# A change to a kernel

A Trainium2 kernel in raw Bass. Each change is traced through the code before it is run; then its result is given, and at the end why.

## The inputs

From the reference program:

~~~python
D_MODEL = 1024
BATCH = 1
SEQ = 512
DEPTH = 2
DEC_BATCH = 1
DEC_SEQ = 1024
PAST_LEN = 128
HEAD_DIM = 64
GRID_W = 64
Q_BLOCK = 128
ROT_DIM = HEAD_DIM // 4
ROPE_THETA = 500000.0
AXIAL_THETA = 10000.0
A_PATTERNS = ((128, 1), (512, 4), (2048, 16))
A_HEADS_PER_GROUP = 4
A_GROUPS = len(A_PATTERNS)
A_WIDTH = A_GROUPS * A_HEADS_PER_GROUP * HEAD_DIM
A_OUT = A_HEADS_PER_GROUP * HEAD_DIM
B_Q_HEADS = 12
B_KV_HEADS = 4
B_Q_WIDTH = B_Q_HEADS * HEAD_DIM
B_KV_WIDTH = B_KV_HEADS * HEAD_DIM
AB_IN = 3 * A_WIDTH + B_Q_WIDTH + 2 * B_KV_WIDTH
AB_OUT = A_OUT + B_Q_WIDTH
C_Q_HEADS = 16
C_KV_HEADS = 4
C_RADIUS = 128
C_Q_WIDTH = C_Q_HEADS * HEAD_DIM
C_KV_WIDTH = C_KV_HEADS * HEAD_DIM
C_IN = C_Q_WIDTH + 2 * C_KV_WIDTH
N_EXPERTS = 16
EXPERT_FF = 1024
CAPACITY_FACTOR = 2
N_EVEN = (DEPTH + 1) // 2
N_ODD = DEPTH // 2
NEG_INF = -1e30
EPS = 1e-6
kernel_name = "hybrid_dilated_axial_sink_ec_encoder"
_drawn_inputs = setup_inputs
def setup_inputs(seed: int = 0) -> dict:
    key = jax.random.key(seed)
    ks = jax.random.split(key, 20)
    f32 = jnp.float32
    def nrm(k, shape, scale):
        return jax.random.normal(k, shape, f32) * scale
    def gain(k, shape):
        return 1.0 + 0.05 * jax.random.normal(k, shape, f32)
    return {
        "x_prompt": nrm(ks[0], (BATCH, SEQ, D_MODEL), 1.0),
        "x_sample": nrm(ks[1], (DEC_BATCH, DEC_SEQ, D_MODEL), 1.0),
        "norm_mix": gain(ks[2], (DEPTH, D_MODEL)),
        "norm_ffn": gain(ks[3], (DEPTH, D_MODEL)),
        "w_in_ab": nrm(ks[4], (N_EVEN, D_MODEL, AB_IN), D_MODEL ** -0.5),
        "qn_a": gain(ks[5], (N_EVEN, A_GROUPS, HEAD_DIM)),
        "kn_a": gain(ks[6], (N_EVEN, A_GROUPS, HEAD_DIM)),
        "qn_b": gain(ks[7], (N_EVEN, HEAD_DIM)),
        "kn_b": gain(ks[8], (N_EVEN, HEAD_DIM)),
        "w_out_ab": nrm(ks[9], (N_EVEN, AB_OUT, D_MODEL), AB_OUT ** -0.5),
        "w_in_c": nrm(ks[10], (N_ODD, D_MODEL, C_IN), D_MODEL ** -0.5),
        "qn_c": gain(ks[11], (N_ODD, HEAD_DIM)),
        "kn_c": gain(ks[12], (N_ODD, HEAD_DIM)),
        "sink_c": nrm(ks[13], (N_ODD, C_Q_HEADS), 0.5),
        "w_out_c": nrm(ks[14], (N_ODD, C_Q_WIDTH, D_MODEL), C_Q_WIDTH ** -0.5),
        "w_router": nrm(ks[15], (DEPTH, D_MODEL, N_EXPERTS), D_MODEL ** -0.5),
        "w_gate": nrm(ks[16], (DEPTH, N_EXPERTS, D_MODEL, EXPERT_FF), D_MODEL ** -0.5),
        "w_up": nrm(ks[17], (DEPTH, N_EXPERTS, D_MODEL, EXPERT_FF), D_MODEL ** -0.5),
        "w_down": nrm(ks[18], (DEPTH, N_EXPERTS, EXPERT_FF, D_MODEL), EXPERT_FF ** -0.5),
    }
def setup_inputs(seed=0):
    import zlib
    import numpy as np
    out = dict(_drawn_inputs(seed))
    spreads = {}
    factors = {'norm_mix': 2.91,
     'qn_a': 5.127,
     'kn_a': 5.827,
     'qn_b': 5.88,
     'kn_b': 5.768,
     'qn_c': 5.93,
     'kn_c': 6.644,
     'sink_c': 8.0}
    for name, (base, spread) in spreads.items():
        noise = np.random.default_rng([zlib.crc32(name.encode()), seed]).standard_normal(out[name].shape)
        drawn = base * np.exp(spread * noise) if base else spread * noise
        out[name] = __import__('jax').numpy.asarray(drawn.astype(out[name].dtype))
    for name, factor in factors.items():
        out[name] = (out[name] * factor).astype(out[name].dtype)
    return out
~~~

## The kernel

This version passes the check below. Parts that the changes do not touch are left out, as marked.

~~~python
from contextlib import ExitStack
import numpy as np
import concourse.bass as bass
from concourse import mybir
F32 = mybir.dt.float32
F32R = mybir.dt.float32r
U32 = mybir.dt.uint32
ALU = mybir.AluOpType
ACT = mybir.ActivationFunctionType
AX = mybir.AxisListType
P = 128
SEQ, DEC_SEQ = 512, 1024
TOK = SEQ + DEC_SEQ
NT = TOK // P
PT = SEQ // P
D = 1024
KD = D // P
HD = 64
# ... lines 19 to 21 left out
NE, FF = 16, 1024
CAP_P, CAP_S = 2 * SEQ // NE, 2 * DEC_SEQ // NE
CAP = CAP_P + CAP_S
EPS = 1e-6
SCALE = HD ** -0.5
REC = HD + 2
BLK = 4
WQ = 4
# ... lines 30 to 40 left out
def rope_tables():
    part = []
# ... lines 43 to 45 left out
    part = np.stack(part).transpose(2, 0, 1, 3, 4)
# ... lines 47 to 59 left out
class Phase:
    def __init__(self, nc, state):
        self.nc, self.state = nc, state
        self.mem, self.sems, self.names = ExitStack(), ExitStack(), []
        state["n"] += 1
    def sb(self, name, shape, dt=F32):
        return self.mem.enter_context(self.nc.sbuf_tensor(f"{name}_{self.state['n']}", shape, dt))
    def psum(self, name, shape):
        return self.mem.enter_context(self.nc.psum_tensor(f"{name}_{self.state['n']}", shape, F32))
    def sem(self, name):
        s = self.sems.enter_context(self.nc.semaphore(f"{name}_{self.state['n']}"))
        self.names.append(s)
        return s
    def pool_dma_sem(self, name):
        return self.state["kept"].enter_context(self.nc.semaphore(f"{name}_{self.state['n']}"))
# ... lines 75 to 81 left out
        self.state["stack"], self.state["old"] = self.sems, self.names
class Chain:
    def __init__(self, eng, sem, base=0):
        self.eng, self.sem, self.base, self.n = eng, sem, base, 0
    def link(self, ins):
        ins.then_inc(self.sem, 1)
        self.n += 1
        self.eng.wait_ge(self.sem, self.base + self.n)
def wait_alone(eng, sem, value, tally):
    eng.wait_ge(sem, value)
    eng.sem_inc(tally, 1)
def spread(ap, axis, n):
    ap = ap.unsqueeze(axis)
    shape = list(ap.shape)
    shape[axis] = n
    return ap.broadcast_to(shape)
# ... lines 98 to 133 left out
def token_rows(rows, t, kind):
    g = t >= PT
    stride, first, n, u = STRIDES[kind][g], SEQ * g, (SEQ, DEC_SEQ)[g], t - PT * g
    r, part = divmod(u, n // stride // P)
    return rows[first:first + n].rearrange("(i r) c -> r i c", r=stride)[r, part * P:(part + 1) * P]
RING, LAG, HELD = 6, 5, 4
NC_MAX = 6 * HD
LEAST = -3.0e38
class Work:
# ... lines 143 to 178 left out
        for half in range(2):
# ... lines 180 to 211 left out
    def dense_order(self):
# ... lines 213 to 215 left out
        for i in range(self.N):
            us = [("U", i * per + x) for x in range(per)]
            tiles = [("P", i * NT + t) for t in range(PT + 2 if i == 0 else PT, NT)]
# ... lines 219 to 221 left out
            for x, tile in enumerate(tiles):
                at = [(j + 1) * free // len(tiles) for j in range(len(tiles))]
# ... lines 224 to 268 left out
        last_in, self.before = {}, {}
# ... lines 270 to 292 left out
def attention_phase(nc, state, name, steps, hT, roots, x_rows, norm_gain, identity, masks, mask0, table, sink=None,
                    ring=None, loaded=None, split=False, follow=None, w_out=None):
    ph = Phase(nc, state)
# ... lines 296 to 309 left out
    KW = KD // WQ
# ... lines 311 to 314 left out
    XH = {"b": 4, "a": 2, "c": 3}[name]
# ... lines 316 to 324 left out
    wh, wl, raw, ident, ring0 = ring["high"], ring["low"], ring["raw"], ring["ident"], ring["first"]
# ... lines 326 to 329 left out
    half = ph.sb("half", [P, nh])
# ... lines 331 to 334 left out
    ss = ph.sb("ss", [P, 2, nh])
    ms = ph.sb("ms", [P, 2, nh])
    rstd = ph.sb("rstd", [P, 2, nh])
# ... lines 338 to 364 left out
    const_in, ident_in, gn_in = ph.sem("const_in"), ph.sem("ident_in"), ph.sem("gn_in")
    w_in = [ph.sem(f"w_in{x}") for x in range(RING)]
    x_in = [ph.sem(f"x_in{x}") for x in range(XH)]
# ... lines 368 to 371 left out
    summed, gained, crossed = ph.sem("summed"), ph.sem("gained"), ph.sem("crossed")
    rstd_ready, normed, turned = ph.sem("rstd_ready"), ph.sem("normed"), ph.sem("turned")
# ... lines 374 to 377 left out
    dve_order, pool_order, sink_ready = ph.sem("dve_order"), ph.sem("pool_order"), ph.sem("sink_ready")
    half_ready, tally = ph.sem("half_ready"), ph.sem("tally")
# ... lines 380 to 383 left out
    def cols(q):
# ... lines 385 to 401 left out
    with nc.Block() as block:
# ... lines 403 to 459 left out
        def _(pool):
            chain = Chain(pool, pool_order)
            pool.memset(half[:, :], -0.5).then_inc(half_ready, 1)
            pool.wait_ge(half_ready, 1)
            def token_root(n):
                i, t = work.norms[n]
                b, at = n % 2, (slice(None), order_of[i], slice(t, t + 1))
# ... lines 467 to 472 left out
            def head_roots(p):
# ... lines 474 to 482 left out
                for a in range(S1):
                    for f in range(2):
                        c0, c1 = (2 * a + f) * R1, (2 * a + 1 - f) * R1
                        ins = pool.tensor_tensor(qx[:, b, :, c0:c0 + R1], x[:, :, c1:c1 + R1],
# ... lines 487 to 502 left out
        def _(act):
# ... lines 504 to 543 left out
            def exponentials(u):
# ... lines 545 to 552 left out
                for c, (h, t, k0, nk, mask) in enumerate(segs):
                    x = off + c
                    ins = act.activation(prob[:, u % 2, c * KC:c * KC + nk * P], psS[:, u % 2, c * 512:c * 512 + nk * P],
                                         ACT.Exp, bias=nbias[:, g % 4, x:x + 1], scale=SCALE,
                                         accum_out=den[:, g % 4, x:x + 1])
# ... lines 558 to 606 left out
        def _(dve):
            chain = Chain(dve, dve_order)
# ... lines 609 to 613 left out
            def weight_low(q):
                dve.wait_ge(w_high, q - skip + 1)
                for k in range(KW):
                    ins = dve.scalar_tensor_tensor(wl[:, spot_of(q), k, 0:cols(q)], raw_quarter(q)[:, k],
# ... lines 618 to 632 left out
            def rotate(p):
# ... lines 634 to 636 left out
                dve.wait_ge(gained, p + 1)
# ... lines 638 to 640 left out
            def scale(p):
                b = p % 2
                dve.wait_ge(rstd_ready, p + 1)
# ... lines 644 to 653 left out
            def low(p):
                ps, tc = room_of("T", p), tile_cols(p)
                dve.wait_ge(high_out, p + 1)
                ne, no = pairs + single, pairs
                blk = ps[:, 0:ne * P].rearrange("p (a c) -> p a c", c=P)
                dve.tensor_tensor(qT[HD:P, 0:nq:2, tc], blk[0:HD], qT[0:HD, 0:nq:2, tc].bitcast(F32), ALU.subtract)
                dve.tensor_tensor(qT[0:HD, 1:nq:2, tc], blk[HD:P, 0:no], qT[HD:P, 1:nq:2, tc].bitcast(F32), ALU.subtract)
                dve.tensor_tensor(kT[:, :, 1, tc], ps[:, kblk:TC].rearrange("p (h c) -> p h c", c=P),
                                  kT[:, :, 0, tc].bitcast(F32), ALU.subtract).then_inc(low_out, 1)
            def maximum(u):
# ... lines 664 to 672 left out
                else:
                    at = segs[0][4] - mask0
# ... lines 675 to 679 left out
                if sink is None:
                    dve.tensor_scalar(nbias[:, r, hs], nmax[:, r, hs], -SCALE, None, ALU.mult).then_inc(max_ready, 1)
                else:
# ... lines 683 to 685 left out
                    dve.tensor_tensor(sbias[:, r, hs], nbias[:, r, hs], sinks[:, h0:h0 + 2], ALU.add).then_inc(max_ready, 1)
            def output(g):
# ... lines 688 to 709 left out
                else:
                    out = osb[:, p % OR:p % OR + ns, h] if dense else osb[:, p % OR]
                    ins = dve.tensor_tensor(out, o, spread(rden[:, r, 0:ns], 2, HD), ALU.mult)
# ... lines 713 to 719 left out
            def copies(u):
                for k in range(len(units[u][2])):
                    if not work.by_act(u, k):
# ... lines 723 to 726 left out
                        dve.tensor_copy(pT[:, slot, at:at + w], room_of("R", u, k)[:, 0:w]).then_inc(pT_dve, 1)
# ... lines 728 to 757 left out
        def _(pe):
# ... lines 759 to 772 left out
            def turn_x(n, h):
                x = 2 * n + h
                pe.wait_ge(x_in[x % XH], 16 * (x // XH) + 16)
# ... lines 776 to 779 left out
            def project(p, half):
# ... lines 781 to 784 left out
                if n:
                    pe.wait_ge(x_low, 2 * n[-1] + half + 1)
# ... lines 787 to 826 left out
            def weigh(g):
# ... lines 828 to 830 left out
                for u in groups[g]:
                    segs = units[u][1]
                    for k, blocks in enumerate(units[u][2]):
                        copied(u, k)
                        slot, at = work.spot(u, k)
# ... lines 836 to 857 left out
ORDER = list(range(PT, NT)) + list(range(PT))
AFF_ROWS = 112
EARLY = 8
def choose(dve, chain, best, at, aff, rows, columns):
    for c in columns:
        e8 = slice(8 * c, 8 * c + 8)
# ... lines 864 to 870 stand in the diff
    ph.sb("w_room", [P, WQ, KW, D])
# ... lines 872 to 878 stand in the diff
    xb = ph.sb("xb", [P, 2, D])
    yb = ph.sb("yb", [P, 2, D])
    hb = ph.sb("hb", [P, 2, D])
# ... lines 882 to 890 stand in the diff
        nmin, rw = ph.sb("nmin", [P, 4]), ph.sb("rw", [P, 4, 3])
        re, rd, rs = ph.sb("re", [P, 4, 3]), ph.sb("rd", [P, 4, 3]), ph.sb("rs", [P, 4])
        ri, rn = ph.sb("ri", [P, 4]), ph.sb("rn", [P, 4, 3])
        rp = ph.sb("rp", [P, 4, 3, HD])
    ps_t = ph.psum("ps_t", [P, KD, P])
    ps_y = ph.psum("ps_y", [P, D])
    ps_h = ph.psum("ps_h", [P, KD, P])
    ps_l = ph.psum("ps_l", [P, 512])
    ps_a = ph.psum("ps_a", [P, 512])
    const_in, w_split, high_w = ph.sem("const_in"), ph.sem("w_split"), ph.sem("high_w")
    o_in, x_in = [ph.sem("o_in0"), ph.sem("o_in1")], [ph.sem("x_in0"), ph.sem("x_in1")]
# ... lines 902 to 916 stand in the diff
        return [n] if 0 <= n < NT else []
    def aff_place(n):
        t = ORDER[n]
        row, t = (0, t) if t < PT else (64 + 32 * ((t - PT) // PT), (t - PT) % PT)
        return aff[row:row + NE, t * P:(t + 1) * P]
    with nc.Block() as block:
        @block.sync
        def _(sp):
            def load_o(n):
                b = n % 2
                if n >= 2:
                    sp.wait_ge(turned, n - 1)
                if ME:
                    sp.dma_start(rec[:, b].rearrange("p s j c -> p s (j c)"),
                                 arec.rearrange("s (t p) c -> t p s c", p=P)[ORDER[n]]).then_inc(o_in[b], 16)
                for rows, c in o_parts:
                    sp.dma_start(ob[:, b, c:c + rows.shape[1]], tiles(rows)[ORDER[n]]).then_inc(o_in[b], 16)
            def load_x(n):
                b = n % 2
                if n >= 2:
                    sp.wait_ge(y_ready, n - 1)
                sp.dma_start(xb[:, b, :], tiles(x_rows)[ORDER[n]]).then_inc(x_in[b], 16)
            def store(n):
                b = n % 2
                sp.wait_ge(y_ready, n + 1)
                sp.dma_start(tiles(y_rows)[ORDER[n]], yb[:, b, :]).then_inc(y_st[b], 16)
                sp.wait_ge(h_ready, n + 1)
# ... lines 944 to 950 stand in the diff
            ph.clear_previous(sp)
            for s in range(2, STEPS):
                for n in at_step(s, 0):
                    load_o(n)
                for n in at_step(s, 3):
# ... lines 956 to 959 left out
            for b in range(2):
                sp.wait_ge(y_st[b], 16 * NT // 2)
                sp.wait_ge(h_st[b], 16 * NT // 2)
        @block.gpsimd
# ... lines 964 to 973 stand in the diff
                act.wait_ge(loaded[q], 16)
                act.copy(wh[:, q * KW:(q + 1) * KW, :], wraw[:, q]).then_inc(high_w, 1)
            w_high(0)
            w_high(1)
            for s in range(STEPS):
# ... lines 979 to 985 stand in the diff
                    if n >= 1:
# ... lines 987 to 996 stand in the diff
                        act.activation(re[:, :, :], rw[:, :, :], ACT.Exp).then_inc(merge_exp, 1)
                if s == 1:
# ... lines 999 to 1008 stand in the diff
            dve.memset(best, 0.0).then_inc(cleared, 1)
            merging, chain = Chain(dve, merge_order), Chain(dve, choice_order)
            def merge_start(n):
                b = n % 2
                dve.wait_ge(o_in[b], OIN * 16 * (n // 2 + 1))
                nb = rec[:, b, :, :, HD].rearrange("p s j -> p j s")
                merging.link(dve.tensor_reduce(nmin[:, :], nb, AX.X, ALU.min))
                dve.tensor_tensor(rw[:, :, :], spread(nmin[:, :], 2, 3), nb, ALU.subtract).then_inc(merge_max, 1)
            def merge_end(n):
# ... lines 1018 to 1023 left out
                merging.link(dve.tensor_tensor(rn[:, :, :], re[:, :, :], spread(ri[:, :], 2, 3), ALU.mult))
                merging.link(dve.tensor_tensor(rp[:, :, :, :], rec[:, b, :, :, 0:HD].rearrange("p s j c -> p j s c"),
                                               spread(rn[:, :, :], 3, HD), ALU.mult))
                dve.tensor_reduce(ob[:, b, 0:A_OUT].rearrange("p (j c) -> p j c", j=4),
                                  rp[:, :, :, :].rearrange("p j s c -> p j c s"), AX.X, ALU.add).then_inc(merged, 1)
            def w_low(q):
# ... lines 1030 to 1069 stand in the diff
                if s == 0:
                    w_low(1)
# ... lines 1072 to 1088 stand in the diff
                if ME:
                    pe.wait_ge(merged, n + 1)
                pe.wait_ge(o_in[n % 2], OIN * 16 * (n // 2 + 1))
                if n >= 1:
                    pe.wait_ge(ol_out, n)
                for k in range(KD):
                    ins = pe.transpose(ps_t[:, k, :], ob[:, n % 2, k * P:(k + 1) * P], ident)
                ins.then_inc(turned, 1)
            def multiply(n, part):
                b = n % 2
                if part == 0:
# ... lines 1100 to 1128 stand in the diff
                if n >= 1:
                    pe.wait_ge(a_out, n)
                pe.transpose(ps_a[0:NE, 0:P], la[:, :], ident).then_inc(a_turned, 1)
            for s in range(STEPS):
                for n in at_step(s, 1):
                    turn_o(n)
# ... lines 1135 to 1147 stand in the diff
        n = AFF_ROWS
        self.aff, self.best, self.at = lists
        self.atf = ph.sb("atf", [n, CAP_S])
        self.back, self.backf = ph.sb("back", [n, CAP_S]), ph.sb("backf", [n, CAP_S])
        self.cols, self.late = ph.sb("cols", [P, 4 * n]), ph.sb("late", [P, 3, NE])
        self.ps, self.ident, self.idx, self.gate = ps, ident, idx, gate
        self.order, self.found, self.turned = ph.sem("topk_order"), ph.sem("found"), ph.sem("topk_turned")
        self.chosen = ph.sem("chosen")
    def vector(self, dve):
        best, at, atf, aff = self.best, self.at, self.atf, self.aff
        back, backf, cols, late, n = self.back, self.backf, self.cols, self.late, AFF_ROWS
        first, second = slice(64, 64 + NE), slice(96, 96 + NE)
        chain = Chain(dve, self.order)
        chain.link(dve.memset(atf[:, :], 0.0))
        choose(dve, chain, best, at, aff, slice(0, n), range(EARLY))
        dve.tensor_copy(back[:, :], best[:, ::-1])
        dve.tensor_copy(atf[0:NE, 0:CAP_P], at[0:NE, 0:CAP_P])
        dve.tensor_scalar(atf[first, :], at[first, :], float(SEQ), None, ALU.add)
        chain.link(dve.tensor_scalar(atf[second, :], at[second, :], float(SEQ + SEQ), None, ALU.add))
        dve.tensor_copy(backf[:, :], atf[:, ::-1]).then_inc(self.found, 1)
        dve.wait_ge(self.turned, 1)
# ... lines 1169 to 1181 stand in the diff
        pe.wait_ge(self.found, 1)
        for k, rows in enumerate((self.best, self.atf, self.back, self.backf)):
            ins = pe.transpose(self.ps[:, k * n:(k + 1) * n], rows[:, :], self.ident[0:n, 0:n])
        ins.then_inc(self.turned, 1)
        pe.wait_ge(self.chosen, 1)
RAW, SPL, LOOK, FC = 6, 4, 3, 256
def expert_phase(nc, state, w_gate, w_up, w_down, ident, follow, lists, idx, gate, h_rows, y_rows):
    ph = Phase(nc, state)
    NCH = FF // FC
# ... lines 1191 to 1197 left out
    xT = ph.sb("xT", [P, KD, 2, CAP], F32R)
    second = ph.sb("second", [P, 2, FB, CAP])
    gs, sg = ph.sb("gs", [P, 2, FB, CAP]), ph.sb("sg", [P, 2, FB, CAP])
    us, hid = ph.sb("us", [P, FB, CAP]), ph.sb("hid", [P, 2, FB, CAP])
    hT = ph.sb("hT", [P, FF // P, 2 * CAP], F32R)
    yp = ph.sb("yp", [CAP_P, 2, 2, FC])
# ... lines 1204 to 1209 stand in the diff
    ps_y = ph.psum("ps_y", [P, 2, 512])
    ps_t = ph.psum("ps_t", [P, 2, 512])
    topk = TopK(ph, ps_t[:, 0, :], lists, ident, idx, gate)
    w_in = [ph.sem(f"w_in{s}") for s in range(RAW)]
    w_high, w_low, used = ph.sem("w_high"), ph.sem("w_low"), ph.sem("used")
    second_out, summed, added = ph.sem("second_out"), ph.sem("summed"), ph.sem("added")
    silu_done, hid_done, h_high, h_low = ph.sem("silu_done"), ph.sem("hid_done"), ph.sem("h_high"), ph.sem("h_low")
# ... lines 1217 to 1223 stand in the diff
    def x_psum(n):
        return ps_t[:, n % 2, :].rearrange("p (k c) -> p k c", k=4 if n < 2 else 8)
    def banks(kind, c):
        return {"g": ps_g, "u": ps_u, "d": (ps_y, ps_g, ps_u)[c % 3]}[kind]
    S_HI, P_BOTH, S_LO = slice(0, CAP_S), slice(CAP_S, 2 * CAP_S), slice(2 * CAP_S, 2 * CAP)
    P_HI, P_LO = slice(CAP_S, CAP), slice(CAP, 2 * CAP_S)
    def column_half(ps, h):
        return ps[:, :, h * CAP:(h + 1) * CAP]
    with nc.Block() as block:
        @block.sync
        def _(sp):
            ph.clear_previous(sp)
            with sp.Fori(0, NE) as e:
                for j, (kind, c) in enumerate(chunks):
                    w = {"g": w_gate, "u": w_up, "d": w_down}[kind]
                    sp.wait_ge(w_low, e * N + j + 1)
                    sp.dma_start(raw[:, j % RAW], w[e].rearrange("(k p) f -> p k f", p=P)[:, :, c * FC:(c + 1) * FC])\
                      .then_inc(w_in[j % RAW], 16)
            for to, source, arrived in follow:
                sp.dma_start(to, source).then_inc(arrived, 16)
        @block.gpsimd
        def _(pool):
            def gather(e, n):
                wait_alone(pool, x_turned, n * XB, tally)
                pool.tensor_copy(take_s[:, :], idx[:, bass.ds(e + 32, 1)])
                pool.tensor_copy(take_p[:, :], idx[0:CAP_P, bass.ds(e, 1)]).then_inc(pool_order, 1)
                wait_alone(pool, pool_order, 2 * n, tally)
                pool.indirect_dma_start(xs[:, :], None, h_rows, bass.IndirectOffsetOnAxis(ap=take_s[:, 0:1], axis=0))\
                    .then_inc(xs_in, 16)
                pool.indirect_dma_start(xp[:, :], None, h_rows, bass.IndirectOffsetOnAxis(ap=take_p[:, 0:1], axis=0))\
                    .then_inc(xp_in, 16)
            def add(e):
# ... lines 1256 to 1262 stand in the diff
                                        compute_op=ALU.add).then_inc(p_added, 16)
# ... lines 1264 to 1281 stand in the diff
        def _(act):
            def high(e, j):
                q = e * N + j
                act.wait_ge(w_in[j % RAW], (e * (N // RAW) + j // RAW) * 16 + 16)
                act.wait_ge(used, q + 1)
                act.copy(wh[:, j % SPL], raw[:, j % RAW]).then_inc(w_high, 1)
            def x_out(e, batches=range(XB)):
                for n in batches:
# ... lines 1290 to 1296 stand in the diff
                        high(e + nxt, nj)
                    if kind == "u":
                        act.wait_ge(summed, e * N + j + 2)
                        act.activation(sg[:, c % 2], gs[:, c % 2], ACT.Silu).then_inc(silu_done, 1)
# ... lines 1301 to 1303 left out
                    if kind == "d":
                        act.copy(yp[:, c % 2, 0], ps[CAP_P:2 * CAP_P, 1, 0:FC]).then_inc(second_out, 1)
                    else:
                        act.copy(second[:, j % 2], column_half(ps, 1)).then_inc(second_out, 1)
                    if kind == "d" and c == 0 and not last:
                        x_out(e + 1, [XB - 1])
                    if kind == "u":
                        act.wait_ge(hid_done, e * NCH + c + 1)
                        act.copy(hT[:, FB * c:FB * c + FB, 0:CAP], hid[:, c % 2]).then_inc(h_high, 1)
# ... lines 1313 to 1322 left out
        def _(dve):
            def low(e, j):
                dve.wait_ge(w_high, e * N + j + 1)
                dve.tensor_tensor(wl[:, j % SPL], raw[:, j % RAW], wh[:, j % SPL].bitcast(F32), ALU.subtract)\
                   .then_inc(w_low, 1)
            def x_out(e, batches=range(XB)):
                for n in batches:
                    dve.wait_ge(x_high, e * XB + n + 1)
                    dve.tensor_tensor(x_slices(1, n), x_psum(n), x_slices(0, n).bitcast(F32), ALU.subtract)\
                       .then_inc(x_low, 1)
            def result(e, j, c):
                if c == 0:
                    dve.wait_ge(added, e + 1)
                ps, cols = banks("d", c), slice(c * FC, (c + 1) * FC)
                dve.wait_ge(second_out, e * N + j + 1)
                dve.tensor_tensor(yp[:, c % 2, 1], ps[0:CAP_P, 1, 0:FC], yp[:, c % 2, 0], ALU.add).then_inc(joined, 1)
                dve.tensor_scalar(cs[:, cols], ps[:, 0, 0:FC], gate[:, bass.ds(e + 32, 1)], None, ALU.mult).then_inc(summed, 1)
                dve.wait_ge(joined, e * NCH + c + 1)
                dve.tensor_scalar(cp[:, cols], yp[:, c % 2, 1], gate[0:CAP_P, bass.ds(e, 1)], None, ALU.mult).then_inc(scaled, 1)
            def expert(e, last):
                for j, (kind, c) in enumerate(chunks):
# ... lines 1344 to 1348 left out
                    else:
                        total = {"g": gs[:, c % 2], "u": us[:, :, :]}[kind]
                        dve.wait_ge(second_out, e * N + j + 1)
                        dve.tensor_tensor(total, column_half(banks(kind, c), 0), second[:, j % 2], ALU.add).then_inc(summed, 1)
                    if kind == "u":
                        dve.wait_ge(summed, e * N + j + 3)
                        dve.wait_ge(silu_done, e * NCH + c + 1)
                        dve.tensor_tensor(hid[:, c % 2], sg[:, c % 2], us[:, :, :], ALU.mult).then_inc(hid_done, 1)
                        dve.wait_ge(h_high, e * NCH + c + 1)
# ... lines 1358 to 1361 left out
                        if c == NCH - 1 and not last:
                            x_out(e + 1, range(XB - 1))
                    if kind == "d" and c == 0 and not last:
                        x_out(e + 1, [XB - 1])
            dve.sem_inc(w_low, RAW)
# ... lines 1367 to 1376 stand in the diff
        @block.tensor
        def _(pe):
            def turn_x(e, batches=range(XB)):
                if 0 in batches:
                    pe.wait_ge(xs_in, 16 * e + 16)
                    pe.wait_ge(xp_in, 16 * e + 16)
                for n in batches:
                    if n == 2:
                        wait_alone(pe, x_low, e * XB + 1, tally)
# ... lines 1386 to 1391 left out
            def expert(e, last):
                pe.wait_ge(x_low, e * XB + XB)
                for j, (kind, c) in enumerate(chunks):
# ... lines 1395 to 1397 left out
                    if kind == "d":
                        for k in range(KD):
                            if c == 0 and k in (0, KD - 2):
                                pe.wait_ge(h_low, e * NCH + (NCH - 1 if k == 0 else NCH))
                            fl = dict(start=(k == 0), stop=False)
                            high, low, end = wh[:, j % SPL, k], wl[:, j % SPL, k], k == KD - 1
# ... lines 1404 to 1427 left out
            pe.sem_inc(used, SPL)
# ... lines 1429 to 1434 left out
def encoder(nc, a, stop=99):
    dram = lambda name, shape: nc.dram_tensor(name, shape, F32, kind="Internal").ap()
    y_rows, x_rows = a["y"], a["x"]
    h_rows = dram("h_rows", (TOK, D))
    arec = dram("arec", (3, TOK, 4 * REC))
# ... lines 1440 to 1445 left out
    with ExitStack() as ctx:
        state = {"n": 0, "old": [], "stack": None, "kept": ctx}
        idx = ctx.enter_context(nc.sbuf_tensor("idx", [P, 64], U32))
        gate = ctx.enter_context(nc.sbuf_tensor("gate", [P, 64], F32))
# ... lines 1450 to 1452 left out
        ident = ctx.enter_context(nc.sbuf_tensor("ident", [P, P], F32))
        low_at = -(-nc.sbuf_base // 32) * 32
        low = ctx.enter_context(nc.sbuf_tensor("ring_low", [P, RING, KD // WQ, NC_MAX], F32R))
# ... lines 1456 to 1459 left out
        arrivals = {n: [ctx.enter_context(nc.semaphore(f"{n}{q}")) for q in range(WQ)] for n in ("ab_out", "c_out", "c_in")}
        kept = dict(low=low, raw=raw, w_out=w_raw, ident=ident[:, :])
        def out_weights(w, name):
            return dict(w=w.rearrange("(q k p) n -> q p k n", q=WQ, p=P), loaded=arrivals[name])
        def moe(layer, o_parts, rec, loaded, x_in, follow=()):
            with nc.sbuf_tensor(f"aff{layer}", [AFF_ROWS, SEQ], F32) as aff, \
# ... lines 1466 to 1472 stand in the diff
        high = lambda layer: nc.sbuf_tensor(f"ring_high{layer}", [P, RING, KD // WQ, NC_MAX], F32R)
        with high(0) as wh:
            with nc.sbuf_tensor("hTh", [P, KD, TOK], F32R) as hTh, nc.sbuf_tensor("hTl", [P, KD, TOK], F32R) as hTl:
                attention_phase(nc, state, "b",
                                [dict(kind="b", nq=B_NQ, nkv=1, order=0, w=a["w_b"], gain=a["gain_b"], out=by_tile(ob, B_NQ))],
                                (hTh, hTl), roots, x_rows, a["gain_mix"][0], a["identity"], None, 0, a["rope_axial"],
                                ring=dict(kept, high=wh, first=0), follow=dict(w=a["w_a"][0][0], cols=6 * HD))
# ... lines 1480 to 1488 left out
        with high(1) as wh:
            with nc.sbuf_tensor("hTh1", [P, KD, TOK], F32R) as hTh, nc.sbuf_tensor("hTl1", [P, KD, TOK], F32R) as hTl:
# ... lines 1491 to 1496 left out
def lay_out(i):
    def rows(x):
        return np.ascontiguousarray(np.broadcast_to(x, (P, x.shape[-1])))
    def by_group(w, parts, groups=GROUPS):
        got = []
        for g in range(groups):
            cols = np.concatenate([w[:, c + g * n:c + (g + 1) * n] for c, n in parts], 1)
# ... lines 1504 to 1511 left out
    def gains(q, k, nq, nkv=1):
        return rows(np.concatenate([q] * nq + [k] * nkv))
    part, axial = rope_tables()
    return {
        "x": np.concatenate([i["x_prompt"][0], i["x_sample"][0]]),
        "gain_mix": np.stack([np.ascontiguousarray(x.reshape(KD, P).T) for x in i["norm_mix"]]), "gain_ffn": np.stack([rows(x) for x in i["norm_ffn"]]),
# ... lines 1518 to 1523 stand in the diff
        "rope_a": part, "rope_c": np.ascontiguousarray(part[:, 0:1]), "rope_axial": np.ascontiguousarray(axial[:, None]),
    }
def kernel(**inputs):
    import concourse.bacc as _bacc
    from concourse.bass_utils import run_bass_kernel_spmd as _run
    arrays = {f"in_{k}": np.ascontiguousarray(v) for k, v in lay_out({k: np.asarray(v) for k, v in inputs.items()}).items()}
# ... lines 1530 to 1535 left out
~~~

## The check

Each version is built for the chip and then run in the instruction-level simulator with its race detector on. The run must end, and the outputs must be finite and agree with the reference within bounds. A version can fail by a data race, a semaphore race, a deadlock, NaN or inf, wrong values, a read of memory that it has not written, or a refusal by the build. The simulator fills memory that was never written with NaN and refuses most reads of bytes that still belong to an earlier tile. The race detector takes semaphore waits and drains, with what follows from them, as order. Queue order serves between TensorE's matmuls and transposes, except in the row-tile case below; on another engine it does not order a compute instruction's write after an earlier compute instruction's read, whatever the distance. It also counts as data races, when nothing orders them, two engines on one PSUM bank and 32-partition quadrant, reads included; two matmuls from different row tiles of one tiling mode into one bank and quadrant; and two Pool instructions in which different Q7 cores both read or both write the same 16 partitions, the cores being counted from each operand's start partition. A wait on an engine's compute instruction covers its earlier compute instructions. Most reads of SBUF or PSUM bytes last written under another tensor's name are refused, padding included.

## Change 1, to the kernel above

~~~diff
--- before.py
+++ after.py
@@ -864,7 +864,7 @@
         chain.link(dve.max(best[rows, e8], aff[rows, :]))
         dve.max_index(at[rows, e8], best[rows, e8], aff[rows, :])
         chain.link(dve.match_replace(aff[rows, :], best[rows, e8], aff[rows, :], -1.0))
-def output_phase(nc, state, o_parts, arec, x_rows, gain, w_router, ring, loaded, y_rows, h_rows, lists):
+def output_phase(nc, state, o_parts, arec, x_rows, gain, gain_col, w_router, ring, loaded, y_rows, h_rows, lists):
     ph = Phase(nc, state)
     aff, best, at = lists
     KW = KD // WQ
@@ -872,7 +872,7 @@
     wraw, ident = ring["w_out"], ring["ident"]
     wh = ph.sb("wh", [P, KD, D], F32R)
     wl = ph.sb("wl", [P, KD, D], F32R)
-    wr = ph.sb("wr", [P, KD, NE])
+    wr, wg, gc = ph.sb("wr", [P, KD, NE]), ph.sb("wg", [P, KD, NE]), ph.sb("gc", [P, KD])
     gb = ph.sb("gb", [P, D])
     half = ph.sb("half", [P, 1])
     ob = ph.sb("ob", [P, 2, D])
@@ -882,9 +882,10 @@
     sq = ph.sb("sq", [P, D])
     oTh = ph.sb("oTh", [P, 2, KD, P], F32R)
     oTl = ph.sb("oTl", [P, 2, KD, P], F32R)
-    hT = ph.sb("hT", [P, KD, P])
-    ss, ms, rstd = ph.sb("ss", [P, 1]), ph.sb("ms", [P, 1]), ph.sb("rstd", [P, 1])
-    lmax, lsum, lrec = ph.sb("lmax", [P, 1]), ph.sb("lsum", [P, 1]), ph.sb("lrec", [P, 1])
+    yT = ph.sb("yT", [P, KD, P])
+    ss, ms, rstd = ph.sb("ss", [P, 1]), ph.sb("ms", [P, 1]), ph.sb("rstd", [P, 2])
+    lmax, lneg = ph.sb("lmax", [P, 1]), ph.sb("lneg", [P, 1])
+    lsum, lrec = ph.sb("lsum", [P, 1]), ph.sb("lrec", [P, 1])
     le, la = ph.sb("le", [P, NE]), ph.sb("la", [P, NE])
     if arec is not None:
         rec = ph.sb("rec", [P, 2, 3, 4, REC])
@@ -902,15 +903,16 @@
     merge_max, merge_exp, merged = ph.sem("merge_max"), ph.sem("merge_exp"), ph.sem("merged")
     turned, oh_out, ol_out = ph.sem("turned"), ph.sem("oh_out"), ph.sem("ol_out")
     multiplied, y_ready, squared = ph.sem("multiplied"), ph.sem("y_ready"), ph.sem("squared")
-    rstd_ready, h_ready, h_turned, hT_out = ph.sem("rstd_ready"), ph.sem("h_ready"), ph.sem("h_turned"), ph.sem("hT_out")
+    rstd_ready, h_ready, y_turned, yT_out = ph.sem("rstd_ready"), ph.sem("h_ready"), ph.sem("y_turned"), ph.sem("yT_out")
     routed, lmax_ready, lexp, aff_ready = ph.sem("routed"), ph.sem("lmax_ready"), ph.sem("lexp"), ph.sem("aff_ready")
     a_turned, a_out, cleared = ph.sem("a_turned"), ph.sem("a_out"), ph.sem("cleared")
     y_st, h_st = [ph.sem("y_st0"), ph.sem("y_st1")], [ph.sem("h_st0"), ph.sem("h_st1")]
     merge_order, recip_order, pool_order = ph.sem("merge_order"), ph.sem("recip_order"), ph.sem("pool_order")
-    choice_order, tally = ph.sem("choice_order"), ph.sem("tally")
+    choice_order, tally, gained = ph.sem("choice_order"), ph.sem("tally"), ph.sem("gained")
+    max_order, router_in = ph.sem("max_order"), ph.sem("router_in")
     ME = arec is not None
     OIN = len(o_parts) + ME
-    STEPS = NT + 5
+    STEPS = NT + 4
     tiles = lambda rows: rows.rearrange("(t p) d -> t p d", p=P)
     def at_step(s, lag):
         n = s - lag
@@ -944,7 +946,8 @@
                 sp.dma_start(tiles(h_rows)[ORDER[n]], hb[:, b, :]).then_inc(h_st[b], 16)
             load_o(0)
             load_o(1)
-            sp.dma_start(wr[:, :, :], w_router.rearrange("(k p) e -> p k e", p=P)).then_inc(const_in, 16)
+            sp.dma_start(wr[:, :, :], w_router.rearrange("(k p) e -> p k e", p=P)).then_inc(router_in, 16)
+            sp.dma_start(gc[:, :], gain_col).then_inc(router_in, 16)
             sp.dma_start(gb[:, :], gain).then_inc(const_in, 16)
             load_x(0)
             load_x(1)
@@ -964,10 +967,15 @@
         def _(pool):
             chain = Chain(pool, pool_order)
             chain.link(pool.memset(half[:, :], -0.5))
+            wait_alone(pool, router_in, 32, tally)
+            pool.tensor_tensor(wg[:, :, :], wr[:, :, :], spread(gc[:, :], 2, NE), ALU.mult).then_inc(gained, 1)
             for n in range(NT):
                 wait_alone(pool, squared, n + 1, tally)
                 chain.link(pool.tensor_scalar(ms[:, :], ss[:, :], 1.0 / D, EPS, ALU.mult, ALU.add))
-                pool.tensor_tensor(rstd[:, :], ms[:, :], half[:, :], ALU.pow).then_inc(rstd_ready, 1)
+                if n >= 2:
+                    wait_alone(pool, lexp, n - 1, tally)
+                    wait_alone(pool, h_ready, n - 1, tally)
+                pool.tensor_tensor(rstd[:, n % 2:n % 2 + 1], ms[:, :], half[:, :], ALU.pow).then_inc(rstd_ready, 1)
         @block.scalar
         def _(act):
             def w_high(q):
@@ -979,7 +987,7 @@
                 for n in at_step(s, 1):
                     act.wait_ge(turned, n + 1)
                     if n >= 2:
-                        act.wait_ge(multiplied, 2 * (n - 1))
+                        act.wait_ge(multiplied, n - 1)
                     act.copy(oTh[:, n % 2], ps_t[:, :, :]).then_inc(oh_out, 1)
                 for n in at_step(s, 3):
                     act.wait_ge(y_ready, n + 1)
@@ -987,10 +995,10 @@
                         act.wait_ge(squared, n)
                         act.wait_ge(rstd_ready, n)
                     act.activation(sq[:, :], yb[:, n % 2, :], ACT.Square, accum_out=ss[:, :]).then_inc(squared, 1)
-                for n in at_step(s, 4):
-                    act.wait_ge(lmax_ready, n + 1)
-                    act.activation(le[:, :], ps_l[:, 0:NE], ACT.Exp, bias=lmax[:, :], scale=1.0,
-                                   accum_out=lsum[:, :]).then_inc(lexp, 1)
+                    act.wait_ge(y_turned, n + 1)
+                    if n >= 1:
+                        act.wait_ge(routed, n)
+                    act.copy(yT[:, :, :], ps_h[:, :, :]).then_inc(yT_out, 1)
                 if ME:
                     for n in at_step(s, 0):
                         act.wait_ge(merge_max, n + 1)
@@ -999,10 +1007,9 @@
                     w_high(2)
                     w_high(3)
                 for n in at_step(s, 3):
-                    act.wait_ge(h_turned, n + 1)
-                    if n >= 1:
-                        act.wait_ge(routed, n)
-                    act.copy(hT[:, :, :], ps_h[:, :, :]).then_inc(hT_out, 1)
+                    act.wait_ge(lmax_ready, n + 1)
+                    act.activation(le[:, :], ps_l[:, 0:NE], ACT.Exp, bias=lneg[:, :], scale=rstd[:, n % 2:n % 2 + 1],
+                                   accum_out=lsum[:, :]).then_inc(lexp, 1)
         @block.vector
         def _(dve):
             dve.memset(aff, 0.0).then_inc(cleared, 1)
@@ -1030,40 +1037,31 @@
                 ks = slice(q * KW, (q + 1) * KW)
                 dve.wait_ge(high_w, q + 1)
                 dve.tensor_tensor(wl[:, ks, :], wraw[:, q], wh[:, ks, :].bitcast(F32), ALU.subtract).then_inc(w_split, 1)
+            def scaled_tile(n):
+                b = n % 2
+                if n == 0:
+                    dve.wait_ge(const_in, 16)
+                dve.wait_ge(rstd_ready, n + 1)
+                if n >= 2:
+                    dve.wait_ge(h_st[b], 16 * (n // 2))
+                dve.scalar_tensor_tensor(hb[:, b, :], yb[:, b, :], rstd[:, b:b + 1], gb[:, :], ALU.mult, ALU.mult)\
+                   .then_inc(h_ready, 1)
             w_low(0)
             for s in range(STEPS):
                 for n in at_step(s, 3):
                     b = n % 2
-                    dve.wait_ge(multiplied, 2 * n + 2)
+                    dve.wait_ge(multiplied, n + 1)
                     dve.wait_ge(x_in[b], 16 * (n // 2 + 1))
                     if n >= 2:
                         dve.wait_ge(y_st[b], 16 * (n // 2))
+                        dve.wait_ge(y_turned, n - 1)
                     dve.tensor_tensor(yb[:, b, :], ps_y[:, :], xb[:, b, :], ALU.add).then_inc(y_ready, 1)
-                for n in at_step(s, 4):
-                    dve.wait_ge(routed, n + 1)
-                    dve.tensor_reduce(lmax[:, :], ps_l[:, 0:NE], AX.X, ALU.max, negate=True).then_inc(lmax_ready, 1)
                 if ME:
                     for n in at_step(s, 0):
                         merge_start(n)
-                for n in at_step(s, 4):
-                    dve.wait_ge(lexp, n + 1)
-                    dve.reciprocal(lrec[:, :], lsum[:, :]).then_inc(recip_order, 1)
-                    dve.wait_ge(recip_order, n + 1)
-                    if n >= 1:
-                        dve.wait_ge(a_turned, n)
-                    dve.tensor_scalar(la[:, :], le[:, :], lrec[:, :], None, ALU.mult).then_inc(aff_ready, 1)
                 for n in at_step(s, 1):
                     dve.wait_ge(oh_out, n + 1)
                     dve.tensor_tensor(oTl[:, n % 2], ps_t[:, :, :], oTh[:, n % 2].bitcast(F32), ALU.subtract).then_inc(ol_out, 1)
-                for n in at_step(s, 3):
-                    b = n % 2
-                    if n == 0:
-                        dve.wait_ge(const_in, 32)
-                    dve.wait_ge(rstd_ready, n + 1)
-                    if n >= 2:
-                        dve.wait_ge(h_st[b], 16 * (n // 2))
-                    dve.scalar_tensor_tensor(hb[:, b, :], yb[:, b, :], rstd[:, :], gb[:, :], ALU.mult, ALU.mult)\
-                       .then_inc(h_ready, 1)
                 if ME:
                     for n in at_step(s, 0):
                         merge_end(n)
@@ -1072,17 +1070,35 @@
                 if s == 1:
                     w_low(2)
                     w_low(3)
-                for n in at_step(s, 4):
+                for n in at_step(s, 3):
+                    b = n % 2
+                    if n < NT - 1:
+                        scaled_tile(n)
+                    dve.wait_ge(routed, n + 1)
+                    dve.wait_ge(rstd_ready, n + 1)
+                    if n >= 1:
+                        dve.wait_ge(lexp, n)
+                    dve.tensor_reduce(lmax[:, :], ps_l[:, 0:NE], AX.X, ALU.max, negate=True).then_inc(max_order, 1)
+                    dve.wait_ge(max_order, n + 1)
+                    dve.tensor_tensor(lneg[:, :], lmax[:, :], rstd[:, b:b + 1], ALU.mult).then_inc(lmax_ready, 1)
+                    dve.wait_ge(lexp, n + 1)
+                    dve.reciprocal(lrec[:, :], lsum[:, :]).then_inc(recip_order, 1)
+                    dve.wait_ge(recip_order, n + 1)
+                    if n >= 1:
+                        dve.wait_ge(a_turned, n)
+                    dve.tensor_scalar(la[:, :], le[:, :], lrec[:, :], None, ALU.mult).then_inc(aff_ready, 1)
+                    if n == 2 * PT:
+                        dve.wait_ge(a_out, n)
+                    if 2 * PT <= n < 2 * PT + 3:
+                        done = 3 * (n - 2 * PT)
+                        choose(dve, chain, best, at, aff, slice(64, AFF_ROWS),
+                               range(EARLY + done, EARLY + min(done + 3, EARLY)))
                     dve.wait_ge(a_turned, n + 1)
                     if n == 0:
                         dve.wait_ge(cleared, 2)
                     dve.tensor_copy(aff_place(n), ps_a[0:NE, 0:P]).then_inc(a_out, 1)
-                    if n == 2 * PT - 1:
-                        dve.wait_ge(a_out, n + 1)
-                    if 2 * PT - 1 <= n < 2 * PT + 2:
-                        done = 3 * (n - 2 * PT + 1)
-                        choose(dve, chain, best, at, aff, slice(64, AFF_ROWS),
-                               range(EARLY + done, EARLY + min(done + 3, EARLY)))
+                    if n == NT - 1:
+                        scaled_tile(n)
         @block.tensor
         def _(pe):
             def turn_o(n):
@@ -1100,29 +1116,30 @@
                     pe.wait_ge(ol_out, n + 1)
                     if n >= 1:
                         pe.wait_ge(y_ready, n)
-                for k in range(part * KD // 2, (part + 1) * KD // 2):
+                for k in range(part * KW, (part + 1) * KW):
                     if n == 0 and k % KW == 0:
                         pe.wait_ge(w_split, k // KW + 1)
                     for c in range(2):
                         cs = slice(c * 512, c * 512 + 512)
                         ins = exact3(pe, ps_y[:, cs], (oTh[:, b, k, :], oTl[:, b, k, :]), (wh[:, k, cs], wl[:, k, cs]),
                                      k == 0, k == KD - 1)
-                ins.then_inc(multiplied, 1)
-            def turn_h(n):
-                pe.wait_ge(h_ready, n + 1)
+                if part == WQ - 1:
+                    ins.then_inc(multiplied, 1)
+            def turn_y(n):
+                pe.wait_ge(y_ready, n + 1)
                 if n >= 1:
-                    pe.wait_ge(hT_out, n)
+                    pe.wait_ge(yT_out, n)
                 for k in range(KD):
-                    ins = pe.transpose(ps_h[:, k, :], hb[:, n % 2, k * P:(k + 1) * P], ident)
-                ins.then_inc(h_turned, 1)
+                    ins = pe.transpose(ps_h[:, k, :], yb[:, n % 2, k * P:(k + 1) * P], ident)
+                ins.then_inc(y_turned, 1)
             def route(n):
                 if n == 0:
-                    pe.wait_ge(const_in, 32)
-                pe.wait_ge(hT_out, n + 1)
+                    pe.wait_ge(gained, 1)
+                pe.wait_ge(yT_out, n + 1)
                 if n >= 1:
                     pe.wait_ge(lexp, n)
                 for k in range(KD):
-                    ins = pe.matmul(ps_l[:, 0:NE], hT[:, k, :], wr[:, k, :], start=(k == 0), stop=(k == KD - 1))
+                    ins = pe.matmul(ps_l[:, 0:NE], yT[:, k, :], wg[:, k, :], start=(k == 0), stop=(k == KD - 1))
                 ins.then_inc(routed, 1)
             def turn_a(n):
                 pe.wait_ge(aff_ready, n + 1)
@@ -1135,13 +1152,16 @@
                 for n in at_step(s, 2):
                     multiply(n, 0)
                 for n in at_step(s, 3):
-                    turn_h(n)
-                for n in at_step(s, 4):
-                    turn_a(n)
+                    turn_y(n)
                 for n in at_step(s, 2):
                     multiply(n, 1)
                 for n in at_step(s, 3):
                     route(n)
+                for n in at_step(s, 2):
+                    multiply(n, 2)
+                    multiply(n, 3)
+                for n in at_step(s, 3):
+                    turn_a(n)
     ph.close()
 class TopK:
     def __init__(self, ph, ps, lists, ident, idx, gate):
@@ -1169,13 +1189,13 @@
         chain.link(dve.tensor_copy(cols[:, :], self.ps[:, 0:4 * n]))
         va, ia = cols[:, first], cols[:, n + 64:n + 64 + NE]
         vb, ib = cols[:, 2 * n + 96:2 * n + 96 + NE], cols[:, 3 * n + 96:3 * n + 96 + NE]
-        dve.tensor_copy(self.gate[:, 0:NE], cols[:, 0:NE])
         dve.tensor_copy(self.idx[:, 0:NE], cols[:, n:n + NE])
-        dve.tensor_tensor(self.gate[:, 32:32 + NE], va, vb, ALU.max)
         dve.tensor_tensor(late[:, 0, :], va, vb, ALU.is_ge)
         chain.link(dve.tensor_tensor(late[:, 1, :], ia, ib, ALU.subtract))
         chain.link(dve.tensor_tensor(late[:, 2, :], late[:, 0, :], late[:, 1, :], ALU.mult))
         dve.tensor_tensor(self.idx[:, 32:32 + NE], ib, late[:, 2, :], ALU.add).then_inc(self.chosen, 1)
+        dve.tensor_copy(self.gate[:, 0:NE], cols[:, 0:NE])
+        chain.link(dve.tensor_tensor(self.gate[:, 32:32 + NE], va, vb, ALU.max))
         dve.wait_ge(self.chosen, 1)
     def tensor(self, pe):
         n = AFF_ROWS
@@ -1204,6 +1224,7 @@
     cs, cp = ph.sb("cs", [P, D]), ph.sb("cp", [CAP_P, D])
     take_s, take_p = ph.sb("take_s", [P, 1], U32), ph.sb("take_p", [CAP_P, 1], U32)
     put_s, put_p = ph.sb("put_s", [P, 1], U32), ph.sb("put_p", [CAP_P, 1], U32)
+    piece_s, piece_p = ph.sb("piece_s", [P, NCH], U32), ph.sb("piece_p", [CAP_P, NCH], U32)
     dummy = ph.sb("dummy", [P, 1])
     ps_g = ph.psum("ps_g", [P, 2, 512])
     ps_u = ph.psum("ps_u", [P, 2, 512])
@@ -1217,7 +1238,7 @@
     xs_in, xp_in, s_added, p_added = (ph.pool_dma_sem(n) for n in ("xs_in", "xp_in", "s_added", "p_added"))
     x_turned, x_high, x_low = ph.sem("x_turned"), ph.sem("x_high"), ph.sem("x_low")
     joined, scaled = ph.sem("joined"), ph.sem("scaled")
-    pool_order, tally, asked = ph.sem("pool_order"), ph.sem("tally"), ph.sem("asked")
+    pool_order, tally = ph.sem("pool_order"), ph.sem("tally")
     XB = 3
     def x_slices(h, n):
         return xT[:, 4 * n:4 * n + 4, h, 0:CAP_S] if n < 2 else xT[:, :, h, CAP_S:CAP]
@@ -1256,7 +1277,7 @@
                 wait_alone(pool, scaled, NCH * (e + 1) + 1, tally)
                 pool.tensor_copy(put_s[:, :], idx[:, bass.ds(e + 32, 1)])
                 pool.tensor_copy(put_p[:, :], idx[0:CAP_P, bass.ds(e, 1)]).then_inc(pool_order, 1)
-                wait_alone(pool, pool_order, 2 * e + 3 if not isinstance(e, int) else 2 * NE, tally)
+                wait_alone(pool, pool_order, 2 * e + 3, tally)
                 pool.indirect_dma_start(y_rows, bass.IndirectOffsetOnAxis(ap=put_s[:, 0:1], axis=0), cs[:, :], None,
                                         compute_op=ALU.add).then_inc(s_added, 16)
                 pool.indirect_dma_start(y_rows, bass.IndirectOffsetOnAxis(ap=put_p[:, 0:1], axis=0), cp[:, :], None,
@@ -1264,18 +1285,33 @@
                 wait_alone(pool, s_added, 16 * e + 16, tally)
                 wait_alone(pool, p_added, 16 * e + 16, tally)
                 pool.sem_inc(added, 1)
+            def add_by_chunk(e):
+                for c in range(NCH):
+                    pool.tensor_scalar(piece_s[:, c:c + 1], idx[:, e + 32:e + 33], float(NCH), float(c), ALU.mult, ALU.add)
+                    ins = pool.tensor_scalar(piece_p[:, c:c + 1], idx[0:CAP_P, e:e + 1], float(NCH), float(c), ALU.mult, ALU.add)
+                ins.then_inc(pool_order, 1)
+                wait_alone(pool, pool_order, 2 * NE, tally)
+                pieces = y_rows.rearrange("t (c f) -> (t c) f", f=FC)
+                for c in range(NCH):
+                    cols = slice(c * FC, (c + 1) * FC)
+                    wait_alone(pool, scaled, NCH * e + c + 2, tally)
+                    pool.indirect_dma_start(pieces, bass.IndirectOffsetOnAxis(ap=piece_s[:, c:c + 1], axis=0), cs[:, cols],
+                                            None, compute_op=ALU.add).then_inc(s_added, 16)
+                    pool.indirect_dma_start(pieces, bass.IndirectOffsetOnAxis(ap=piece_p[:, c:c + 1], axis=0), cp[:, cols],
+                                            None, compute_op=ALU.add).then_inc(p_added, 16)
+                wait_alone(pool, s_added, 16 * (e + NCH), tally)
+                wait_alone(pool, p_added, 16 * (e + NCH), tally)
             pool.sem_inc(added, 1)
             pool.wait_ge(topk.chosen, 1)
             pool.indirect_dma_start(xs[:, :], None, h_rows, bass.IndirectOffsetOnAxis(ap=idx[:, 32:33], axis=0))\
                 .then_inc(xs_in, 16)
             pool.indirect_dma_start(xp[:, :], None, h_rows, bass.IndirectOffsetOnAxis(ap=idx[0:CAP_P, 0:1], axis=0))\
                 .then_inc(xp_in, 16)
-            pool.sem_inc(asked, 1)
             pool.sem_inc(pool_order, 1)
             with pool.Fori(0, NE - 1) as e:
                 gather(e + 1, e + 1)
                 add(e)
-            add(NE - 1)
+            add_by_chunk(NE - 1)
         def split_at(j):
             return (j + LOOK) % N, (j + LOOK) // N
         @block.scalar
@@ -1290,7 +1326,7 @@
                     act.wait_ge(x_turned, e * XB + n + 1)
                     act.copy(x_slices(0, n), x_psum(n)).then_inc(x_high, 1)
             def expert(e, last):
-                act.activation(dummy[:, :], gate[:, 0:1], ACT.Silu)
+                act.activation(dummy[:, :], ident[:, 0:1], ACT.Silu)
                 for j, (kind, c) in enumerate(chunks):
                     nj, nxt = split_at(j)
                     if not (nxt and last):
@@ -1367,10 +1403,12 @@
             dve.sem_inc(summed, 2)
             dve.sem_inc(scaled, 1)
             topk.vector(dve)
-            dve.wait_ge(asked, 1)
-            for j in range(LOOK):
+            dve.wait_ge(xs_in, 16)
+            dve.wait_ge(xp_in, 16)
+            low(0, 0)
+            x_out(0)
+            for j in range(1, LOOK):
                 low(0, j)
-            x_out(0)
             with dve.Fori(0, NE - 1) as e:
                 expert(e, False)
             expert(NE - 1, True)
@@ -1466,7 +1504,7 @@
                     nc.sbuf_tensor(f"best{layer}", [AFF_ROWS, CAP_S], F32) as best, \
                     nc.sbuf_tensor(f"at{layer}", [AFF_ROWS, CAP_S], U32) as at:
                 lists = (aff[:, :], best[:, :], at[:, :])
-                output_phase(nc, state, o_parts, rec, x_in, a["gain_ffn"][layer], a["w_router"][layer],
+                output_phase(nc, state, o_parts, rec, x_in, a["gain_ffn"][layer], a["gain_ffn_col"][layer], a["w_router"][layer],
                              kept, loaded, y_rows, h_rows, lists)
                 expert_phase(nc, state, a["w_gate"][layer], a["w_up"][layer], a["w_down"][layer], kept["ident"], follow,
                              lists, idx[:, :], gate[:, :], h_rows, y_rows)
@@ -1518,6 +1556,7 @@
         "w_a": w_a, "w_b": w_b, "w_c": w_c,
         "gain_a": np.stack([gains(i["qn_a"][0, s], i["kn_a"][0, s], 2, 2) for s in range(3)]),
         "gain_b": gains(i["qn_b"][0], i["kn_b"][0], B_NQ), "gain_c": gains(i["qn_c"][0], i["kn_c"][0], C_NQ),
+        "gain_ffn_col": np.stack([np.ascontiguousarray(x.reshape(KD, P).T) for x in i["norm_ffn"]]),
         "sink": rows(i["sink_c"][0]), "w_out_ab": i["w_out_ab"][0], "w_out_c": i["w_out_c"][0],
         "w_router": i["w_router"], "w_gate": i["w_gate"], "w_up": i["w_up"], "w_down": i["w_down"],
         "identity": np.eye(P, dtype=np.float32), "masks": mask_table(),
~~~

### Trace

1. Hunks in order.
- `output_phase` gains `gain_col`.
- New tiles `wg` [P,8,16], `gc` [P,8] and `lneg`; `hT` becomes `yT`; `rstd` becomes two columns.
- New semaphores `gained`, `max_order`, `router_in`; `STEPS` is 16.
- Router and gain DMAs go to `router_in`.
- Pool forms `wg` and guards `rstd` by `lexp` and `h_ready`.
- ACT copies `ps_h` to `yT` early and takes Exp with `scale=rstd`, `bias=lneg`.
- DVE moves the routing chain to lag 3, adds `scaled_tile`, and runs `choose` at n=8..10.
- PE splits `multiply` into four parts and transposes `yb`.
- TopK signals `chosen` before the `gate` writes.
- The expert phase adds `piece_s`/`piece_p` and `add_by_chunk`, drops `asked`, feeds the dummy from `ident`, and reorders the DVE prologue.
- `lay_out` adds `gain_ffn_col`.

2. Constants. `const_in` now has one printed DMA, `gb`, and the wait is 16. `router_in` receives two DMAs and Pool waits 32, the full total, so no partial count can pass it. `gc` is `x.reshape(KD, P).T`, element [p,k] = gain[k*128+p], matching `"(k p) e -> p k e"`. Pool touches SBUF only. `route(0)` waits `gained` 1 before reading `wg`.

3. Algebra. Logit = rstd · sum(y·gain·w). `lmax` holds −max of the unscaled logits (`negate=True`); rstd is positive, so `lneg` = −max·rstd and Exp gives exp(rstd·l − rstd·max). The ScalarE page allows a [P,1] pointer for scale as well as bias. Only rounding changes, which could swap a near tie in the choice; nothing printed makes that likely.

4. Can Pool overwrite `rstd` too early? For n=2, column 0, it waits `lexp` 1 and `h_ready` 1: Exp 0 and `scaled_tile(0)` are complete. The `lneg` read of tile 0 precedes `lmax_ready` 1, which Exp 0 awaited. For n=11 the waits are 10, reached by tile 9. `scaled_tile(11)` comes last and nothing on Pool needs it. `ms` is rewritten after `squared` n+1, and ACT had waited `rstd_ready` n, so the earlier pow has finished reading. Ordered.

5. Does a step cycle? Take s=5.
- PE: turn_o(4), multiply(3,0), turn_y(2), multiply(3,1), route(2), multiply(3,2..3), turn_a(2).
- ACT: oTh(4), Square(2), yT(2), merge Exp(5), Exp(2).
- DVE: yb(2), merge_start(5), oTl(4), merge_end(5), scaled and routing of 2.
- DVE yb(2) needs `multiplied` 3 and `y_turned` 1, from step 4 or before.
- multiply(3,0) needs `ol_out` 4 (step 4) and `y_ready` 3 (this yb). turn_y then has its input; ACT copies after `routed` 2; route needs `yT_out` 3 and `lexp` 2.
- DVE waits `routed` 3; Exp(2) follows `lmax_ready` 3; turn_a follows `aff_ready` 3, and DVE then waits `a_turned` 3.

Every wait points backwards. At s=2, multiply(0) needs `w_split` 4, supplied by `w_low(2)` and `w_low(3)` at s=1. At s=14 n is 11, the last; s=15 leaves lag 3 empty. SP lines 956–959 are left out; a store at lag 4 would reach 11 at s=15.

6. `multiplied` now rises once per tile, on part 3 only. ACT waits n−1 before overwriting the oTh slot of tile n−2; DVE waits n+1. Both match. Parts cover k = 0..1, 2..3, 4..5, 6..7, so `k == 0` and `k == KD - 1` keep one group in `ps_y`. The interleaved work writes `ps_h`, `ps_l` and `ps_a`, other banks: 2+2+2+1+1 = 8.

7. Who still reads `yb` slot 0 when tile 2 is written? SP: `y_st[0]` 16. PE: `y_turned` 1. ACT Square: `scaled_tile(0)` waited `rstd_ready` 1, after `squared` 1. DVE's own `scaled_tile(0)` read is covered by its later wait on `max_order` 1, a later DVE instruction. `hb` is now read only by DMA and guarded by `h_st`.

8. Small tiles. `lmax` is rewritten after `lexp` n, hence after the old `lneg` read. `lneg` waits `max_order` n+1, covering the same-engine read the VectorE page warns about. `le` and `lsum` are rewritten after `lmax_ready` n+1, which covers the earlier DVE reads. `la` waits `a_turned` n. `ps_l`: reduce after `routed`, Exp after `lmax_ready`, next route after `lexp`; no two engines meet. `ps_h` and `yT` alternate through `yT_out` and `routed`.

9. `choose` at n=8: `ORDER` puts the eight sample tiles first, so `a_out` 8 means rows 64..111 are filled. Ranges are 8..10, 11..13, 14..15: all of the late columns. Tiles 8..11 write rows 0..15 only, disjoint.

10. TopK. `chosen` rides on the second `idx` write and covers the first. PE's wait on it still follows the `cols` read of PSUM. `gate` gets its last write under `chain.link`, before DVE reads it in `result`. ACT no longer reads `gate`; `ident` was loaded long before.

11. DVE prologue. `wait_ge(xs_in, 16)`: could the second gather's increments meet it? That gather waits `x_turned` 3, and PE's batch 2 waits `x_low` 1, which follows this DVE wait; only the first DMA counts. `low(0,0)` before `x_out(0)` needs `w_high` 1; formerly three were required before any `x_low`, so the new order asks less of ACT's left-out prologue. `high` waits on `w_in` and `used`, and SP has six `w_low` credits, so delaying low 1 and 2 blocks nobody.

12. `add_by_chunk(15)`. `pool_order`: 1 + 15 gathers + 15 adds = 31, and the last piece write makes 32 = `2 * NE`. That wait covers all eight tensor_scalars, each with its operands starting at partition 0. Indices are at most 1535·4+3 = 6143, exact in fp32. `pieces` is [6144,256], contiguous, so row 4t+c is columns c·256 onward of token t.

13. Waits there: `scaled` 4·15+c+2, i.e. 62..65; DVE gives 1+60+c+1. The `cs` write precedes the `cp` write that signals, so it is covered. Later chunks write other columns than the DMA in flight reads. Does `cs` of expert 15 overwrite data of expert 14? `result` waits `added` 16 = 1+15, reached after those DMAs completed. Final totals: 15·16+4·16 = 304 = 16·(15+4), on both semaphores, the full sum. Sample and prompt rows, and the column chunks, are disjoint, so no accumulate reads bytes another is writing; expert 14's adds were awaited.

14. Space: `wg` 512 bytes plus under 100 elsewhere; the total cannot be formed. Semaphores: three more in the output phase, one fewer in the experts.

15. Nothing found fails. The riskiest access is the overlapped chunk scatter from `cs`, closed by `wait_alone(pool, scaled, NCH * e + c + 2, tally)` and the final 304. Remaining doubt lies in near ties of routing and the left-out SP lines. The forecast is a pass.

Verdict before the run: it passes the check (chance of passing: 86 in 100).

### Result

The version passed the check. It also gave the right result on a Trainium2 chip.

## Why change 1 passed

A near version deadlocked:

~~~text
DeadlockException: Deadlock detected!
simulate(): machine quiescent with 9 timeline(s) still parked — deadlock:
  The program has branches, so an instruction said to be still to come may never run.
  Core 0: DVE is stuck at I-19889 (EventSemaphore, just before kernel.py:1047): const_in_3 (Sem204) is 48 and must be >= 64. Everything found on this core that adds to it has run; SP I-19374 (DMACopy, kernel.py:951) is the last in program order.
[cut]
~~~

From that version to this one:

~~~diff
--- before.py
+++ after.py
@@ -910,5 +910,5 @@
     merge_order, recip_order, pool_order = ph.sem("merge_order"), ph.sem("recip_order"), ph.sem("pool_order")
     choice_order, tally, gained = ph.sem("choice_order"), ph.sem("tally"), ph.sem("gained")
-    max_order = ph.sem("max_order")
+    max_order, router_in = ph.sem("max_order"), ph.sem("router_in")
     ME = arec is not None
     OIN = len(o_parts) + ME
@@ -947,6 +947,6 @@
             load_o(0)
             load_o(1)
-            sp.dma_start(wr[:, :, :], w_router.rearrange("(k p) e -> p k e", p=P)).then_inc(const_in, 16)
-            sp.dma_start(gc[:, :], gain_col).then_inc(const_in, 16)
+            sp.dma_start(wr[:, :, :], w_router.rearrange("(k p) e -> p k e", p=P)).then_inc(router_in, 16)
+            sp.dma_start(gc[:, :], gain_col).then_inc(router_in, 16)
             sp.dma_start(gb[:, :], gain).then_inc(const_in, 16)
             load_x(0)
@@ -968,5 +968,5 @@
             chain = Chain(pool, pool_order)
             chain.link(pool.memset(half[:, :], -0.5))
-            wait_alone(pool, const_in, 48, tally)
+            wait_alone(pool, router_in, 32, tally)
             pool.tensor_tensor(wg[:, :, :], wr[:, :, :], spread(gc[:, :], 2, NE), ALU.mult).then_inc(gained, 1)
             for n in range(NT):
@@ -1041,5 +1041,5 @@
                 b = n % 2
                 if n == 0:
-                    dve.wait_ge(const_in, 64)
+                    dve.wait_ge(const_in, 16)
                 dve.wait_ge(rstd_ready, n + 1)
                 if n >= 2:
~~~

The fragile place is the constant loads of `output_phase`. Three SP DMAs bring `wr`, `gc` and `gb`, and two engines wait for different subsets of them.

This version gives Pool its own semaphore. `wr` and `gc` each add 16 to `router_in`, and `wait_alone(pool, router_in, 32, tally)` asks for the full total. `gb` alone adds 16 to `const_in`, and `dve.wait_ge(const_in, 16)` in `scaled_tile` asks for exactly that.

The near version put all three on `const_in`, 48 in all. Its Pool wait of 48 could be met, but `dve.wait_ge(const_in, 64)` asked for a fourth increment that does not exist. The message says so: DVE is stuck with `const_in_3` at 48 where 64 is needed, and everything found that adds to it has run.

The deciding rule is in the code: a wait must not exceed what its producers add. The DMA page supplies the other half: only the full count shows that all data landed, so waiting on 32 of a shared 48 would not have proved `wr` and `gc` present. Separate semaphores make each wait a full total.

DVE's wait stands inside tile 0's `scaled_tile`, ahead of its write of `hb`, so `h_ready` and everything behind it would likely stall; the message counts nine parked timelines and, as cut here, shows only DVE's.

The trace in hindsight. Step 2 decided it: it counted two DMAs on `router_in` against 32 and the one printed DMA on `const_in` against 16, the very balance the near version lacked. Recounts agree: `pool_order` 1 + 15 + 15 + 1 = 32, `scaled` 62..65, scatter totals 240 + 64 = 304, PSUM banks 8.

Steps 5 (SP's later stores) and 11 (ACT's prologue) leaned on left-out lines, and step 14 could form no space total. The pass, with the stated correct run on the chip, settles those doubts and the near-tie doubt of step 3 for the inputs run.

To carry over. When a change adds or moves DMAs on a shared load semaphore, add up the increments that remain on each semaphore and compare every wait with that total; give consumers of different subsets their own semaphore.
